# A change to a kernel

A Trainium2 kernel in raw Bass. Each change is traced through the code before it is run; then its result is given, and at the end why.

## The inputs

From the reference program:

~~~python
D_MODEL = 1024
BATCH = 1
SEQ = 512
DEPTH = 1
D_MIX = D_MODEL
GDN_HEADS = 4
GDN_DK = 128
GDN_DV = 128
GDN_CONV = 4
GDN_CHUNK = 64
NSA_HEADS = 8
NSA_KV = 2
NSA_DH = 64
CMP_BLOCK = 32
CMP_STRIDE = 16
CMP_HIDDEN = 128
SEL_BLOCK = 64
SEL_TOPK = 16
WINDOW = 512
SEL_QCHUNK = 32
WIN_QBLOCK = 128
ROPE_THETA = 500000.0
ROPE_DIM = NSA_DH // 4
D_FF = 2816
EPS = 1e-6
NEG = -1e30
BIG = 1e30
W_GDN_QKV = GDN_HEADS * (2 * GDN_DK + GDN_DV)
W_GDN_Z = GDN_HEADS * GDN_DV
W_GDN_A = GDN_HEADS
W_GDN_B = GDN_HEADS
W_NSA_Q = NSA_HEADS * NSA_DH
W_NSA_KV = 2 * NSA_KV * NSA_DH
W_NSA_GATE = 3 * NSA_HEADS
D_IN = W_GDN_QKV + W_GDN_Z + W_GDN_A + W_GDN_B + W_NSA_Q + 3 * W_NSA_KV + W_NSA_GATE
kernel_name = "hybrid_gdn_nsa_macaron_block"
_drawn_inputs = setup_inputs
def setup_inputs(seed: int = 0) -> dict:
    key = jax.random.key(seed)
    ks = jax.random.split(key, 24)
    f32 = jnp.float32
    def nrm(k, shape, scale):
        return jax.random.normal(k, shape, f32) * scale
    def gain(k, shape):
        return 1.0 + 0.02 * jax.random.normal(k, shape, f32)
    dt = jnp.exp(jax.random.uniform(ks[9], (DEPTH, GDN_HEADS), f32) * (jnp.log(0.1) - jnp.log(0.001)) + jnp.log(0.001))
    return {
        "x": jax.random.normal(ks[0], (BATCH, SEQ, D_MODEL), f32),
        "ffn1_norm": gain(ks[1], (DEPTH, D_MODEL)),
        "ffn1_w_gate": nrm(ks[2], (DEPTH, D_MODEL, D_FF), D_MODEL ** -0.5),
        "ffn1_w_up": nrm(ks[3], (DEPTH, D_MODEL, D_FF), D_MODEL ** -0.5),
        "ffn1_w_down": nrm(ks[4], (DEPTH, D_FF, D_MODEL), D_FF ** -0.5),
        "mix_norm": gain(ks[5], (DEPTH, D_MODEL)),
        "w_in": nrm(ks[6], (DEPTH, D_MODEL, D_IN), D_MODEL ** -0.5),
        "gdn_conv_w": nrm(ks[7], (DEPTH, GDN_CONV, W_GDN_QKV), GDN_CONV ** -0.5),
        "gdn_a_log": jnp.log(jax.random.uniform(ks[8], (DEPTH, GDN_HEADS), f32, 1.0, 16.0)),
        "gdn_dt_bias": dt + jnp.log(-jnp.expm1(-dt)),
        "gdn_out_norm": gain(ks[10], (DEPTH, GDN_DV)),
        "cmp_pe_k": nrm(ks[11], (DEPTH, CMP_BLOCK, NSA_DH), 0.1),
        "cmp_w1_k": nrm(ks[12], (DEPTH, CMP_BLOCK * NSA_DH, CMP_HIDDEN), (CMP_BLOCK * NSA_DH) ** -0.5),
        "cmp_w2_k": nrm(ks[13], (DEPTH, CMP_HIDDEN, NSA_DH), CMP_HIDDEN ** -0.5),
        "cmp_pe_v": nrm(ks[14], (DEPTH, CMP_BLOCK, NSA_DH), 0.1),
        "cmp_w1_v": nrm(ks[15], (DEPTH, CMP_BLOCK * NSA_DH, CMP_HIDDEN), (CMP_BLOCK * NSA_DH) ** -0.5),
        "cmp_w2_v": nrm(ks[16], (DEPTH, CMP_HIDDEN, NSA_DH), CMP_HIDDEN ** -0.5),
        "w_out": nrm(ks[17], (DEPTH, D_MIX, D_MODEL), D_MIX ** -0.5),
        "ffn2_norm": gain(ks[18], (DEPTH, D_MODEL)),
        "ffn2_w_gate": nrm(ks[19], (DEPTH, D_MODEL, D_FF), D_MODEL ** -0.5),
        "ffn2_w_up": nrm(ks[20], (DEPTH, D_MODEL, D_FF), D_MODEL ** -0.5),
        "ffn2_w_down": nrm(ks[21], (DEPTH, D_FF, D_MODEL), D_FF ** -0.5),
        "final_norm": gain(ks[22], (D_MODEL,)),
    }
def setup_inputs(seed=0):
    import zlib
    import numpy as np
    out = dict(_drawn_inputs(seed))
    spreads = {}
    factors = {'ffn1_norm': 5.504,
     'mix_norm': 3.997,
     'gdn_out_norm': 6.431,
     'cmp_pe_k': 8.0,
     'cmp_pe_v': 25.089,
     'ffn2_norm': 7.949,
     'final_norm': 7.972}
    for name, (base, spread) in spreads.items():
        noise = np.random.default_rng([zlib.crc32(name.encode()), seed]).standard_normal(out[name].shape)
        drawn = base * np.exp(spread * noise) if base else spread * noise
        out[name] = __import__('jax').numpy.asarray(drawn.astype(out[name].dtype))
    for name, factor in factors.items():
        out[name] = (out[name] * factor).astype(out[name].dtype)
    return out
~~~

## The kernel

This version passes the check below. Parts that the changes do not touch are left out, as marked.

~~~python
from collections import namedtuple
from contextlib import ExitStack
import concourse.bass as bass
from concourse import mybir
from concourse.alu_op_type import AluOpType as ALU
ACT = mybir.ActivationFunctionType
F32 = mybir.dt.float32
F32R = mybir.dt.float32r
BF16 = mybir.dt.bfloat16
AX_X = mybir.AxisListType.X
P = 128
SEQ = 512
D_MODEL = 1024
# ... lines 14 to 20 left out
GDN_HEADS, GDN_DK, CONV_TAPS, CHUNK = 4, 128, 4, 64
NSA_HEADS, NSA_KV, NSA_DH = 8, 2, 64
HPG = NSA_HEADS // NSA_KV
CMP_BLOCK, CMP_STRIDE, CMP_HIDDEN = 32, 16, 128
N_CMP = (SEQ - CMP_BLOCK) // CMP_STRIDE + 1
CMP_PAD = 32
# ... lines 27 to 35 left out
def columns(widths):
    at, out = 0, {}
# ... lines 38 to 47 left out
SLOT = 16 * P
HALF = 8 * P
PARTS = (8, 8, 6)
# ... lines 51 to 59 left out
CMP_STEPS = 4
# ... lines 61 to 73 left out
    for part, tiles in enumerate(PARTS):
# ... lines 75 to 83 left out
def down_pieces(part):
    out, at, half_at = [], sum(PARTS[:part]), 0
    for half, tiles in enumerate(HALVES):
# ... lines 87 to 117 left out
BACK = (["vn0"], ["s0"], ["vn1"], ["s1", "o"])
def gdn_rounds():
    out = []
    for p in range(PAIRS):
        t0, t1 = 2 * p, 2 * p + 1
        rounds = [[(p, "g_arg"), (p, "rb"), (p, "kk")], [], [(p, "c1")]]
        for l in range(1, 6):
            rounds += [[(p, "y%d" % l)], [(p, "t%d" % l), (p, "u%d" % l)] if l < 5 else [(p, "u5")]]
        rounds += [[(t0, "uu"), (t1, "uu")], [(p, "w0"), (p, "w1")]]
        if p == 0:
            rounds[1] += [(p, "kq"), (t0, "k_tok")]
            rounds.insert(2, [(t1, "k_tok"), (t0, "v_tok")])
            rounds[3] += [(t1, "v_tok")]
        else:
# ... lines 132 to 139 stand in the diff
                rounds[r] = rounds[r] + jobs
        out += rounds
    back = [[(TT - 2, n) for n in r] for r in BACK] + [[(TT - 1, n) for n in r] for r in BACK]
    return out + back
# ... lines 144 to 150 stand in the diff
NPAIR = TT * 2 * HPG
T_LAG, PV_LAG = 3, 4
NSLOT = NPAIR + PV_LAG + 1
# ... lines 154 to 159 left out
ZO_SLOT = {10 + h: h for h in range(GDN_HEADS)}
# ... lines 161 to 202 left out
def build(nc, dram, out):
    with ExitStack() as ctx:
        def sb(name, cols, dt=F32, side=None, stack=ctx):
            return stack.enter_context(nc.sbuf_tensor(name, [P, cols], dt, side=side) if side
                                       else nc.sbuf_tensor(name, [P, cols], dt))
        def sem(name):
            return ctx.enter_context(nc.semaphore(name))
# ... lines 210 to 214 left out
        ident_bf = sb("ident_bf", P, BF16)
        neg_causal_bf = sb("neg_causal_bf", P, BF16)
        zero_bf = sb("zero_bf", P, BF16)
# ... lines 218 to 246 left out
        B = {}
# ... lines 248 to 262 left out
        cv = right("cv", 2 * SEQ)[:, :].rearrange("p (b t) -> p b t", b=2)
        vnew = right("vnew", SEQ)[:, :].rearrange("p (h t) -> p h t", h=GDN_HEADS)
        for n in ("lt", "uinv", "tinv", "cm1"):
            B[n] = overlay(n)
        state = right("state", SEQ)[:, :].rearrange("p (h t) -> p h t", h=GDN_HEADS)
        state_dec = right("state_dec", SEQ)[:, :].rearrange("p (h t) -> p h t", h=GDN_HEADS)
# ... lines 269 to 274 left out
        kbg2 = pair_of("kbg2")
        vb2 = pair_of("vb2")
        for n, home in (("decay", h_raw[:, 0, :]), ("qk", h_raw[:, 1, :]), ("cm0", sq_sum[:, :])):
            B[n] = home.rearrange("p (h t) -> p h t", h=GDN_HEADS)
        kdec2 = sq
# ... lines 280 to 287 left out
        c_next = h_raw.rearrange("p b t -> p (b t)")
        kqv = sb("kqv", 12 * SEQ)[:, :].rearrange("p (t s) -> p t s", s=SEQ)
        nq_rot = sb("nq_rot", HPG * SEQ)[:, :].rearrange("p (t s) -> p t s", s=SEQ)
# ... lines 291 to 304 stand in the diff
        l2rms, l2r, gcl = sb("l2rms", 32), sb("l2r", 32), sb("gcl", 32)
        ea = sb("ea", 4)
        small_feat = z[:, 3, :]
# ... lines 308 to 310 left out
        sums = sb("sums", 2 * TT * NSA_HEADS)
        rsum = sb("rsum", 2 * NPAIR)
        fgate = sb("fgate", 2 * NPAIR)
        cmp_max, cmp_sum, cmp_f = sb("cmp_max", 32), sb("cmp_sum", 32), sb("cmp_f", 32)
# ... lines 315 to 324 stand in the diff
            a, b = KEPT_AT[name]
            return consts[:, a:b]
        def param(name):
            a, b = PARAM_AT[name]
            return params[:, a:b]
        ident, tri, ones = const("ident"), const("tri"), const("ones")[:, 0:1]
        norm_w = param("norms").rearrange("p (m k) -> p m k", k=KT)
        conv_w = param("conv_w").rearrange("p (t j) -> p t j", j=CONV_TAPS)
        def other_half(c):
            return slice((1 - c) * CHUNK, (2 - c) * CHUNK)
        def over(col, n):
            return col.unsqueeze(2).to_broadcast([P, col.shape[1], n])
        def per_head(m, heads=GDN_HEADS):
            return m.unsqueeze(1).to_broadcast([P, heads, m.shape[1]])
        def h4(bank):
            return banks[bank][:, :].rearrange("p (h t) -> p h t", h=4)
# ... lines 341 to 353 left out
        consts_bf = sem("consts_bf")
# ... lines 355 to 419 left out
        half_lo = sem("half_lo")
        half_done = sem("half_done")
# ... lines 422 to 428 stand in the diff
        kcvc_mm = sem("kcvc_mm")
        kc_ready = sem("kc_ready")
# ... lines 431 to 433 left out
        cum_mm = sem("cum_mm")
# ... lines 435 to 455 left out
        job_done = sem("job_done")
        neg_g_ready = sem("neg_g_ready")
# ... lines 458 to 470 stand in the diff
        y_copied = sem("y_copied")
        usb_ready = sem("usb_ready")
        wsb_ready = sem("wsb_ready")
        vnew_ready = sem("vnew_ready")
        sdec_ready = sem("sdec_ready")
        state_ready = sem("state_ready")
        o_ready = sem("o_ready")
        o_sq = sem("o_sq")
# ... lines 479 to 497 left out
        def act_square(act, m, k):
# ... lines 499 to 501 left out
            act.activation(sq[:, k % 2, :], x[:, k, :], ACT.Square).then_inc(sq_ready, 1)
        def act_head_square(act, c):
            act.wait_ge(x_landed[c], 16)
            act.activation(SQ_HEAD[c], x[:, 2 * c:2 * c + 2, :], ACT.Square).then_inc(head_sq, 1)
        def dve_head_sum(dve, c):
# ... lines 507 to 509 left out
            dve.tensor_tensor(sq, sq, SQ_HEAD[c], ALU.add).then_inc(head_sum, 1)
        def dve_head_fold(dve):
            dve.wait_ge(head_sum, 3)
            dve.tensor_tensor(sq_sum[:, :], sq[:, 0, :], sq[:, 1, :], ALU.add).then_inc(head_sum, 1)
# ... lines 514 to 555 left out
        def act_r(act, m):
            act.wait_ge(bc_ready, m + 1)
            act.activation(r_sb, banks[7][:, :], ACT.Copy).then_inc(r_ready, 1)
# ... lines 559 to 569 left out
        def act_hb(act, f, b):
# ... lines 571 to 573 left out
            act.activation(hb_hi[:, b], HB_RAW[b], ACT.Copy).then_inc(hb_hi_ready, 1)
# ... lines 575 to 725 left out
        def pe_down(pe, st):
# ... lines 727 to 729 left out
            if st.at < 2:
                pe.wait_ge(post_done, 5 * (st.n - 1 + st.at))
# ... lines 732 to 788 left out
        def dve_last(dve):
            st = FFN[1][-1]
            def add(half, ab):
# ... lines 792 to 818 left out
        def act_last(act):
            st = FFN[1][-1]
            act.activation(root_first, eps_col, ACT.Sqrt)
            def square(half, ab):
# ... lines 823 to 825 left out
                act.activation(sq[:, ab, t], x[:, 2 * st.at + ab, t], ACT.Square).then_inc(last_sq, 1)
            def root(half):
                act.wait_ge(last_ss, half + 1)
                act.activation(rms[:, 2 * half:2 * half + 2], spare_bank(half)[:, 0:2], ACT.Sqrt,
                               scale=1.0 / D_MODEL, bias=eps_col).then_inc(last_rms, 1)
# ... lines 831 to 1043 left out
        def pool_sums(pool, m):
            pool_clear(pool, m)
            for k in range(KT - 2 if m == 3 else KT - 1):
# ... lines 1047 to 1049 left out
                pool.tensor_tensor(sq_sum[:, :], sq_sum[:, :], sq[:, k % 2, :], ALU.add).then_inc(sq_summed, 1)
        def sp_consts(sp):
# ... lines 1052 to 1056 left out
            for c in range(2):
                ch = slice(c * CHUNK, (c + 1) * CHUNK)
                neg, lev = [dram["consts"][ch, CONST_AT[n][0]:CONST_AT[n][1]] for n in COMPACT]
                sp.dma_start(neg_c[ch], neg[:, ch]).then_inc(compact_landed, 16)
# ... lines 1061 to 1074 left out
        def sp_ffn(sp, f):
            steps = FFN[f]
            for i, st in enumerate(steps):
# ... lines 1078 to 1092 left out
                else:
                    here = raw[:, par, 0:2 * st.tiles * P].rearrange("p (o n) -> p o n", o=2)
# ... lines 1095 to 1113 left out
        def sp_cmp(sp, piece):
            cols = half_cols(piece)
            sp.dma_start(raw[:, 0, cols], dram["w1"][piece // 2, :, cols]).then_inc(w1_landed_after(piece)[0], 16)
        def sp_mixer(sp):
# ... lines 1118 to 1140 left out
            for o in range(OUT_STEPS):
# ... lines 1142 to 1145 left out
                here = raw[:, o % 2, :].rearrange("p (b k n) -> p b k n", b=2, k=KT)
                rows = dram["w_out"][o, :, :].rearrange("p (b k n) -> p b k n", b=2, k=KT)
                sp.dma_start(here[:, :, 0:4, :], rows[:, :, 0:4, :]).then_inc(raw_landed[o % 2], 16)
# ... lines 1149 to 1154 left out
        def act_split(act, step, cols=SLOT):
# ... lines 1156 to 1160 left out
            act.activation(w_hi[:, par, 0:cols], raw[:, par, 0:cols], ACT.Copy).then_inc(hi_ready, 1)
# ... lines 1162 to 1168 left out
        def act_half_split(act, n):
# ... lines 1170 to 1176 left out
            act.activation(w_hi[:, 1, c], raw[:, par, c], ACT.Copy).then_inc(half_hi, 1)
# ... lines 1178 to 1183 left out
        def pe_projection(pe):
# ... lines 1185 to 1195 left out
            for m in range(1, FULL_STEPS):
# ... lines 1197 to 1212 left out
                if 1 <= m - 1 <= 4:
                    for ab in range(2):
                        t = 2 * (m - 2) + ab
                        pe.wait_ge(kqv_sq, t + 1)
                        for tt in range(TT):
# ... lines 1218 to 1222 left out
                            for c in range(2):
                                tok = slice(tt * P + c * CHUNK, tt * P + (c + 1) * CHUNK)
# ... lines 1225 to 1227 left out
        def pe_half(pe, n, g):
# ... lines 1229 to 1241 left out
            if n < 2:
                for t, k in V_ORDER[2 * a:2 * b]:
                    if n == 0 and (t, k) == (0, 0):
                        pe.wait_ge(proj_evac, CONV_EVACS)
                    tok, w = slice(t * P, (t + 1) * P), slice((4 * n + k) * 2 * P, (4 * n + k + 1) * 2 * P)
# ... lines 1247 to 1269 left out
        def dve_half_end(dve, n):
# ... lines 1271 to 1273 left out
            if kind == "cmp":
# ... lines 1275 to 1278 left out
                for r in (1, 0):
# ... lines 1280 to 1282 left out
                    dve.tensor_tensor(cmp_in[ab][:, r, :].rearrange("p (n i) -> p n i", i=CMP_STRIDE),
                                      cmp_in[ab][:, 0, :].rearrange("p (n i) -> p n i", i=CMP_STRIDE),
                                      pos[:, i].unsqueeze(1).to_broadcast([P, SEQ // CMP_STRIDE, CMP_STRIDE]),
                                      ALU.add).then_inc(cmp_in_ready, 1)
# ... lines 1287 to 1302 left out
        def dve_rope(dve, r):
            src, dst = rope_source(r)
            dve.wait_ge(proj_evac, CONV_EVACS + r + 1)
            dve.tensor_tensor(dst, src, const("cos"), ALU.mult).then_inc(rope_a, 1)
# ... lines 1307 to 1309 left out
            dve.tensor_tensor(z[:, 2 + r % 2, :], rope_bank(r)[:, :], const("sin"), ALU.mult).then_inc(rope_b, 1)
            dve.wait_ge(rope_a, r + 1)
            dve.wait_ge(rope_b, r + 1)
            dve.tensor_tensor(dst, dst, z[:, 2 + r % 2, :], ALU.add).then_inc(rope_ready, 1)
        def act_projection(act):
            for m in range(FULL_STEPS):
                if m == 2:
                    act.wait_ge(small_t, 1)
                    act.activation(small, banks[5][:, 0:P].rearrange("p (t n) -> p t n", t=TT),
                                   ACT.Copy).then_inc(small_evac, 1)
# ... lines 1320 to 1324 left out
                if FULL_KIND[m] == "conv":
                    for ab in range(2):
                        t = 2 * conv_pair(m) + ab
                        act.wait_ge(conv_step, CONV_TAPS * (t + 1))
                        act.activation(kqv[:, t, :], cv[:, ab, :], ACT.Silu).then_inc(kqv_ready, 1)
                        if t < 2 * GDN_HEADS:
# ... lines 1331 to 1333 left out
                            act.activation(sq[:, ab, :], kqv[:, t, :], ACT.Square).then_inc(kqv_sq, 1)
                if m == 5:
                    act_scalars(act)
        def dve_projection(dve):
            for m in range(FULL_STEPS):
# ... lines 1339 to 1357 left out
                if FULL_KIND[m] == "small":
# ... lines 1359 to 1362 left out
                    for c in range(2):
                        ch = slice(c * CHUNK, (c + 1) * CHUNK)
                        dve.tensor_copy(ident_c[ch], ident[ch, ch]).then_inc(compact_ready, 1)
                        dve.tensor_copy(ident_turned[:, ch], ident[:, other_half(c)]).then_inc(turned_ready, 1)
# ... lines 1367 to 1369 left out
                if m == 2:
                    dve.wait_ge(small_evac, 1)
                    dve.tensor_tensor(tiny["apd"][:, :].rearrange("p (t h) -> p t h", t=TT), small[:, :, 0:4],
                                      per_head(param("dt_bias"), TT), ALU.add).then_inc(tiny_dve, 1)
                if FULL_KIND[m] == "conv":
                    for ab in range(2):
# ... lines 1376 to 1381 left out
                        for j in range(CONV_TAPS):
# ... lines 1383 to 1386 left out
                            else:
                                dve.wait_ge(conv_step, CONV_TAPS * t + j)
                                c = dve.scalar_tensor_tensor(cv[:, ab, :], tap, w, cv[:, ab, :],
                                                             ALU.mult, ALU.add)
# ... lines 1391 to 1393 left out
        def act_scalars(act):
# ... lines 1395 to 1398 left out
            act.activation(tiny["a_abs"][:, :], tiny["apd"][:, :], ACT.Abs).then_inc(tiny_act, 1)
            act.wait_ge(tiny_act, 2)
            act.activation(tiny["a_exp"][:, :], tiny["a_abs"][:, :], ACT.Exp, scale=-1.0).then_inc(tiny_act, 1)
            act.wait_ge(tiny_act, 3)
            act.activation(tiny["a_ln"][:, :], tiny["a_exp"][:, :], ACT.Ln, bias=ones).then_inc(tiny_act, 1)
            act.activation(ea[:, :], param("a_log"), ACT.Exp).then_inc(tiny_act, 1)
            act.activation(sg_exp, small[:, :, 4:32], ACT.Exp, scale=-1.0).then_inc(tiny_act, 1)
        def act_scalars_end(act):
            act.wait_ge(gcl_ready, 1)
# ... lines 1408 to 1413 stand in the diff
            dve.tensor_scalar(tiny["a_max"][:, :], tiny["apd"][:, :], 0.0, None, ALU.max).then_inc(tiny_dve, 1)
            dve.wait_ge(tiny_dve, 3)
            dve.wait_ge(tiny_act, 4)
            dve.tensor_tensor(tiny["a_max"][:, :], tiny["a_max"][:, :], tiny["a_ln"][:, :], ALU.add)\
# ... lines 1418 to 1420 left out
            dve.scalar_tensor_tensor(tt4(tiny["g"][:, :]), tt4(tiny["a_max"][:, :]), -1.0, per_head(ea[:, :], TT),
                                     ALU.mult, ALU.mult).then_inc(tiny_dve, 1)
            dve.wait_ge(tiny_act, 6)
            dve.tensor_scalar(sg_exp, sg_exp, 1.0, None, ALU.add).then_inc(tiny_dve, 1)
            dve.wait_ge(tiny_dve, 6)
            dve.reciprocal(sg, sg_exp).then_inc(tiny_dve, 1)
        def dve_chunk_sums(dve):
            dve.wait_ge(cum_mm, 1)
# ... lines 1429 to 1433 left out
            dve.tensor_tensor(tt4(tiny["rb"][:, :]), tt4(l2r[:, 0:16]), sg[:, :, 0:4], ALU.mult)\
               .then_inc(tiny_dve, 1)
        def dve_scalars_end(dve):
            dve.wait_ge(tiny_dve, 9)
            dve.wait_ge(tiny_act, 7)
            dve.tensor_tensor(tiny["s_kbg"][:, :], tiny["rb"][:, :], tiny["eg"][:, :], ALU.mult)\
               .then_inc(tiny_dve, 1)
            dve.wait_ge(tiny_act, 8)
            dve.tensor_tensor(tiny["s_kd"][:, :], l2r[:, 0:16], tiny["ekd"][:, :], ALU.mult)\
               .then_inc(tiny_dve, 1)
            dve.tensor_scalar(tiny["rqs"][:, :], l2r[:, 16:32], GDN_DK ** -0.5, None, ALU.mult)\
               .then_inc(tiny_dve, 1)
            dve.wait_ge(tiny_dve, 12)
            dve.tensor_tensor(tiny["rq2"][:, :], tiny["rqs"][:, :], tiny["rqs"][:, :], ALU.mult)\
               .then_inc(tiny_dve, 1)
        def pe_scalars(pe):
            pe.wait_ge(tiny_dve, 5)
# ... lines 1451 to 1456 stand in the diff
            pe.wait_ge(*w1_landed_after(piece))
            if piece == 0:
                pe.wait_ge(cmp_in_ready, 4)
                pe.wait_ge(v_evac, TT)
                pe.wait_ge(consts_bf, 3)
                for g in range(2):
                    pe.matmul(banks[2 + g][0:FOLDS * CMP_PAD, 0:2 * P], zero_bf[:, 0:FOLDS * CMP_PAD],
                              ident_bf[:, :].unsqueeze(1).to_broadcast([P, 2, P]), start=True, stop=False)
# ... lines 1465 to 1472 left out
        def act_hid_parts(act):
            act.wait_ge(cmp_done, 2 * CMP_STEPS)
            for g in range(2):
                act.activation(hid_parts[0:FOLDS * CMP_PAD, g, :], banks[2 + g][0:FOLDS * CMP_PAD, 0:2 * P], ACT.Copy).then_inc(hid_parts_ready, 1)
        def pe_hid(pe):
            pe.wait_ge(hid_parts_ready, 2)
            pe.wait_ge(fold_ready, FOLDS)
            for kv in range(2):
                for g in range(2):
                    at = CMP_PAD * (2 * kv + g)
# ... lines 1483 to 1510 left out
        def act_cmp_pt(act, b):
            act.wait_ge(cmp_pt, b + 1)
            act.activation(p_cmp_t[:, 4 * b:4 * b + 4, :], h4(2 + b), ACT.Copy).then_inc(cmp_pt_evac, 1)
        def pe_scalars(pe):
            pe.wait_ge(tiny_dve, 5)
# ... lines 1516 to 1521 stand in the diff
            for g in range(2):
                act.activation(hid_k[:, g * CMP_PAD:g * CMP_PAD + N_CMP],
                               banks[3][:, 2 * P + CMP_PAD * g:2 * P + CMP_PAD * g + N_CMP], ACT.Silu)\
                   .then_inc(hid_ready, 1)
            for g in range(2):
                at = 2 * P + CMP_PAD * (2 + g)
                act.activation(hid_v[:, g, :].rearrange("p (h n) -> p h n", h=HPG)[:, :, 0:N_CMP],
                               per_head(banks[3][:, at:at + N_CMP], HPG), ACT.Silu).then_inc(hid_ready, 1)
# ... lines 1530 to 1540 left out
        def dve_scores(dve):
# ... lines 1542 to 1544 left out
            for g in range(2):
                bank = banks[2 + g][:, :].rearrange("p (t h n) -> p t h n", t=TT, h=HPG)
                dve.tensor_tensor(s_cmp[:, g], bank, neg, ALU.add).then_inc(cmp_dve, 1)
        def act_cmp_exp(act):
            act.wait_ge(cmp_dve, 4)
            act.activation(s_cmp, s_cmp, ACT.Exp).then_inc(cmp_exp, 1)
        def dve_cmp_softmax(dve, i):
# ... lines 1552 to 1561 left out
            elif i == 3:
# ... lines 1563 to 1566 left out
                dve.tensor_reduce(cmp_sum[:, :], flat, AX_X, ALU.add).then_inc(cmp_dve, 1)
# ... lines 1568 to 1590 left out
        def pe_attention(pe, i):
            if i == 0:
                pe.wait_ge(rope_ready, 6)
                pe.wait_ge(consts_bf, 3)
                pe.wait_ge(proj_evac, CONV_EVACS + 10)
            if i == 1:
                pe.wait_ge(state_ready, 2 * TT + 1)
                pe.wait_ge(o_ready, TT)
# ... lines 1599 to 1644 left out
            if i in FAC_SLOT:
                pe.wait_ge(turned_ready, 2)
                for h in FAC_SLOT[i]:
                    pe.wait_ge(on_ready, h + 1)
                    pe.wait_ge(exp_done, 2 * NPAIR - 3 + h)
                    for tt in range(TT):
                        here = slice(tt * P, (tt + 1) * P)
# ... lines 1652 to 1660 left out
        def act_out_piece(act, piece):
# ... lines 1662 to 1667 left out
            act.activation(w_hi[:, par, c], raw[:, par, c], ACT.Copy).then_inc(hi_ready if piece == 3 else piece_hi, 1)
# ... lines 1669 to 1673 left out
        def act_attention(act, i):
            if T_LAG <= i < NPAIR + T_LAG:
# ... lines 1676 to 1680 left out
                act.activation(p_att_t[u % 4][:, 0:n], t_bank(u)[:, 0:n], ACT.Copy).then_inc(pt_evac_a, 1)
# ... lines 1682 to 1693 left out
            if i - PV_LAG in TILE_ENDS:
                t = TILE_ENDS[i - PV_LAG]
                act.wait_ge(pv_done, i - PV_LAG + 1)
                act.activation(h_hi[:, 4:8, t * P:(t + 1) * P],
                               o_bank(t)[:, :].rearrange("p (h t) -> p h t", h=4), ACT.Copy).then_inc(ocat_hi, 1)
            if i in FAC_SLOT:
                for h in FAC_SLOT[i]:
                    act.wait_ge(og_ready, h + 1)
                    act.activation(h_hi[:, h, :], z[:, h, :], ACT.Copy).then_inc(og_hi, 1)
        def dve_attention(dve, i):
# ... lines 1704 to 1729 left out
            if i in ZO_SLOT:
# ... lines 1731 to 1733 left out
                dve.tensor_tensor(o_h, o_h, over(tiny["fac"][:, h:16:4], P), ALU.mult).then_inc(on_ready, 1)
# ... lines 1735 to 1747 left out
            if i - PV_LAG in TILE_ENDS:
                t = TILE_ENDS[i - PV_LAG]
                here = slice(t * P, (t + 1) * P)
                dve.wait_ge(ocat_hi, TILE_AT[t] + 1)
                dve.tensor_tensor(h_lo[:, 4:8, here], o_bank(t)[:, :].rearrange("p (h t) -> p h t", h=4),
                                  h_hi[:, 4:8, here].bitcast(F32), ALU.subtract).then_inc(ocat_lo, 1)
        def pool_scale(pool, i):
            if i < NPAIR:
                n = (ATT_PAIRS[i][0] + 1) * P
                pool.wait_ge(f_ready, 2 * i + 2)
                for g in range(2):
                    u = 2 * i + g
# ... lines 1760 to 1766 stand in the diff
            q = RING_AT[(n, name)] - 3
            if q < 0:
# ... lines 1769 to 1775 stand in the diff
                       "vn0": [(vnew_ready, 2 * t + 1)], "vn1": [(vnew_ready, 2 * t + 2)],
                       "s0": [(state_ready, 2 * t + 2)],
                       "s1": [(state_ready, 2 * t + 3)]}
            for l in range(1, 6):
                emptied["y%d" % l] = [(y_copied, 5 * t + l)]
                emptied["t%d" % l] = [(t_ready, 5 * t + 1 + l)]
                emptied["u%d" % l] = [(u_ready, 6 * t + 1 + l)]
            for which, count in emptied[job]:
                pe.wait_ge(which, count)
        def level_of(name):
            return int(name[1]) if name[0] in "ytu" and name[1:].isdigit() else 0
        def pe_gdn(pe, n, name):
            if name in ("g_arg", "rb", "kk", "kq", "c1") or level_of(name):
                pe_gdn_pair(pe, n, name)
            elif name == "w0":
                pe_gdn_w(pe, n)
            elif name != "w1":
                pe_gdn_tile(pe, n, name)
        def pe_gdn_pair(pe, p, name):
# ... lines 1795 to 1806 left out
            elif name == "c1":
                pe.wait_ge(c_ready, 6 * p + 1)
            elif name[0] == "y":
                pe.wait_ge(c_ready, 6 * p + l + 1)
# ... lines 1811 to 1814 left out
            for q in range(2 * GDN_HEADS):
                tt, h = 2 * p + q // GDN_HEADS, q % GDN_HEADS
                for c in range(2):
                    ch = slice(c * CHUNK, (c + 1) * CHUNK)
                    tok = slice(tt * P + c * CHUNK, tt * P + (c + 1) * CHUNK)
# ... lines 1820 to 1836 left out
                    mm = pe.matmul(o[ch, q, :], a, b, start=True, stop=True)
            mm.then_inc(job_done, 1)
        def pe_gdn_w(pe, p):
            gdn_bank_free(pe, p, "w0")
            gdn_bank_free(pe, p, "w1")
            pe.wait_ge(k_tok_ready, 4 * p + 4)
            pe.wait_ge(u_ready, 6 * p + 6)
            for q in range(2 * GDN_HEADS):
                for c in range(2):
                    ch = slice(c * CHUNK, (c + 1) * CHUNK)
                    mm = pe.matmul(h8(gbank(p, "w%d" % c))[:, q, :], T4["kbg"][q // GDN_HEADS][ch, q % GDN_HEADS, :],
                                   C["uinv"][ch, q, :], start=True, stop=True)
            mm.then_inc(job_done, 1)
        def pe_gdn_tile(pe, tt, name):
            here = slice(tt * P, (tt + 1) * P)
            p, s = tt // 2, tt % 2
            c = int(name[-1]) if name[-1].isdigit() else 0
# ... lines 1854 to 1868 stand in the diff
                     "o": [(qk_ready, p + 1), (vnew_ready, 2 * tt + 2)]}
            for which, count in waits.get(name, []):
                pe.wait_ge(which, count)
            for h in range(GDN_HEADS):
                q = GDN_HEADS * s + h
                scalar = slice(4 * tt + h, 4 * tt + h + 1)
                if name == "v_tok" and tt == 0 and h == 0:
                    pe.wait_ge(kqv_ready, 12)
                if name == "k_tok":
# ... lines 1878 to 1901 stand in the diff
            if name == "g_arg":
                act.wait_ge(darg_ready, n + 1)
                act.activation(C["decay"], C["decay"], ACT.Exp).then_inc(decay_ready, 1)
# ... lines 1905 to 1914 stand in the diff
            elif name in ("w0", "w1"):
                if name == "w0":
# ... lines 1917 to 1931 stand in the diff
                dve_gdn_pair(dve, n, name)
            else:
                dve_gdn_tile(dve, n, name)
        def dve_gdn_pair(dve, p, name):
            b = h8(gbank(p, name))
            l = level_of(name)
            if name == "g_arg":
                dve.wait_ge(neg_g_ready, p + 1)
# ... lines 1940 to 1947 stand in the diff
                dve.tensor_tensor(C["lt"], b, C["lt"], ALU.mult).then_inc(lt_ready, 1)
            elif name == "kq":
                dve.tensor_tensor(C["qk"], b, C["decay"], ALU.mult).then_inc(qk_ready, 1)
            elif name == "c1":
                dve.wait_ge(compact_ready, 2)
                dve.tensor_tensor(C["tinv"], per_q(ident_c), b, ALU.subtract).then_inc(t_ready, 1)
            elif name[0] == "t":
                dve.wait_ge(t_ready, 5 * p + l)
                dve.tensor_tensor(C["tinv"], C["tinv"], b, ALU.subtract).then_inc(t_ready, 1)
            else:
                dve.wait_ge(u_ready, 6 * p + l)
                dve.tensor_tensor(C["uinv"], C["uinv"], b, ALU.subtract).then_inc(u_ready, 1)
        def dve_gdn_tile(dve, tt, name):
            b = h4(gbank(tt, name))
            s = tt % 2
            if name == "k_tok":
                dve.wait_ge(tiny_dve, 11)
                dve.tensor_tensor(T4["kbg"][s], b, over(tcol("s_kbg", tt), P), ALU.mult).then_inc(k_tok_ready, 1)
                dve.tensor_tensor(T4["kdec"][s], b, over(tcol("s_kd", tt), P), ALU.mult).then_inc(k_tok_ready, 1)
            elif name == "v_tok":
                dve.tensor_tensor(T4["vb"][s], b, over(sg[:, tt, 0:4], P), ALU.mult).then_inc(v_tok_ready, 1)
            elif name[:2] == "vn":
# ... lines 1970 to 1975 stand in the diff
        def pool_gdn(pool, n, name):
            here = slice(n * P, (n + 1) * P)
            def below(l):
                if l == 0:
                    pool.wait_ge(lt_ready, n + 1)
                if l >= 2:
                    done(pool, n, "c1" if l == 2 else "y%d" % (l - 2))
                if l == 2:
                    pool.wait_ge(u_ready, 6 * n + 1)
                pool.tensor_tensor(C["cm%d" % (l % 2)], C["lt"], per_q(level_c[:, l, :]), ALU.mult)\
                    .then_inc(c_ready, 1)
            def negated(p):
# ... lines 1988 to 1993 left out
                pool.tensor_tensor(C["decay"], per_q(neg_c), over(pcol(gcl, p), CHUNK), ALU.subtract)\
                    .then_inc(neg_g_ready, 1)
            if name == "g_arg":
                if n == 0:
                    negated(0)
# ... lines 1999 to 2013 stand in the diff
                pool.tensor_tensor(C["uinv"], per_q(ident_c), C["cm0"], ALU.subtract).then_inc(u_ready, 1)
                below(1)
# ... lines 2016 to 2019 left out
            elif name == "u5" and n + 1 < PAIRS:
                negated(n + 1)
# ... lines 2022 to 2029 stand in the diff
            dve.tensor_tensor(tiny["vv"][:, :], tiny["ssq"][:, :], tiny["rq2"][:, :], ALU.mult)\
               .then_inc(fin_dve, 1)
        def dve_gdn_fin(dve):
            dve.wait_ge(fin_act, 1)
            dve.reciprocal(tiny["o_rstd"][:, :], tiny["o_rms"][:, :]).then_inc(fin_dve, 1)
            dve.wait_ge(fin_dve, 2)
            dve.tensor_tensor(tiny["fac"][:, :], tiny["o_rstd"][:, :], tiny["rqs"][:, :], ALU.mult)\
               .then_inc(fin_dve, 1)
        def act_gdn_rms(act):
            act.wait_ge(fin_dve, 1)
            act.activation(tiny["o_rms"][:, :], tiny["vv"][:, :], ACT.Sqrt, scale=1.0 / GDN_DK, bias=eps_col)\
# ... lines 2041 to 2113 left out
        def act_mixer(act):
# ... lines 2115 to 2121 left out
            act.activation(ident_bf[:, :], ident, ACT.Copy).then_inc(consts_bf, 1)
            act.activation(neg_causal_bf[:, :], const("neg_causal"), ACT.Copy).then_inc(consts_bf, 1)
            act.activation(zero_bf[:, :], ident, ACT.Copy, scale=0.0).then_inc(consts_bf, 1)
# ... lines 2125 to 2172 left out
        def pool_mixer(pool):
# ... lines 2174 to 2178 left out
            pool.memset(state, 0.0).then_inc(state_ready, 1)
# ... lines 2180 to 2264 left out
    same = (i // CHUNK) == (j // CHUNK)
# ... lines 2266 to 2272 left out
    half = ROPE_DIM // 2
# ... lines 2274 to 2291 left out
def lay_out(inp, np):
# ... lines 2293 to 2308 left out
        row = 0
        for half, tiles in enumerate(HALVES):
# ... lines 2311 to 2314 left out
    tiles = w_in[:, TILE_COLS].reshape(KT, P, 12, 2, P)
# ... lines 2316 to 2321 left out
    w1 = np.stack([a["cmp_w1_k"][0], a["cmp_w1_v"][0]]).reshape(2, 2, 16, NSA_DH, CMP_HIDDEN)
    w1 = w1.transpose(0, 1, 3, 2, 4).reshape(CMP_STEPS, NSA_DH, SLOT)
# ... lines 2324 to 2359 left out
~~~

## The check

Each version is built for the chip and then run in the instruction-level simulator with its race detector on. The run must end, and the outputs must be finite and agree with the reference within bounds. A version can fail by a data race, a semaphore race, a deadlock, NaN or inf, wrong values, a read of memory that it has not written, or a refusal by the build. The simulator fills memory that was never written with NaN and refuses most reads of bytes that still belong to an earlier tile.

## Change 1, to the kernel above

~~~diff
--- before.py
+++ after.py
@@ -132,8 +132,6 @@
             rounds[8] += [(p, "kq")]
             rounds[9] += [(t0, "k_tok"), (t1, "k_tok")]
             rounds[10] += [(t0, "v_tok"), (t1, "v_tok")]
-        rounds[-4] += [(t0, "g_bc")]
-        rounds[-3] += [(t1, "g_bc")]
         if p:
             back = [[(t0 - 2, n) for n in r] for r in BACK] + [[(t0 - 1, n) for n in r] for r in BACK]
             for r, jobs in enumerate(back):
@@ -144,7 +142,7 @@
 ROUNDS = gdn_rounds()
 JOBS = [j for r in ROUNDS for j in r if j[1] != "w0"]
 JOB_AT = {j: i for i, j in enumerate(JOBS)}
-RING_JOBS = [j for r in ROUNDS for j in r if j[1] != "o"]
+RING_JOBS = [j for r in ROUNDS for j in r]
 RING_AT = {j: i for i, j in enumerate(RING_JOBS)}
 NJ = len(JOBS)
 FOLDS = 3
@@ -291,14 +289,14 @@
         pre = pre_flat.rearrange("p (b t) -> p b t", b=2)
         hid_parts = pre_flat[:, 0:4 * P].rearrange("p (g n) -> p g n", g=2)
         p_cmp_t = pre_flat[:, 0:8 * P].rearrange("p (n t) -> p n t", t=P)
-        qe2 = cv
+        oq2 = cv
         ident_c = sb("ident_c", CHUNK)[:, :]
         ident_turned = sb("ident_turned", P)[:, :]
         fold = sb("fold", CMP_PAD)[:, :]
         small = sb("small", TT * 32)[:, :].rearrange("p (t n) -> p t n", t=TT)
         kc = sb("kc", CMP_PAD)
         hid_k = sb("hid_k", 2 * CMP_PAD)
-        g_last = sb("g_last", 2 * 2 * GDN_HEADS)[:, :].rearrange("p (b h c) -> p b h c", b=2, c=2)
+        e_sums = sb("e_sums", 3 * 16)
         tiny_names = ["apd", "a_abs", "a_exp", "a_ln", "a_max", "g", "eg", "ekd", "rb", "s_kbg", "s_kd", "s_b",
                       "dgl", "ssq", "rqs", "rq2", "vv", "o_rms", "o_rstd", "fac"]
         tiny = {n: sb("t_" + n, 16) for n in tiny_names}
@@ -315,10 +313,9 @@
         B["ysb"] = ysb
         C = {n: eight(ap.rearrange("p h t -> p (h t)")) for n, ap in B.items()}
         T4 = {}
-        for n, ap in (("kbg", kbg2), ("vb", vb2), ("kdec", kdec2), ("qe", qe2)):
+        for n, ap in (("kbg", kbg2), ("vb", vb2), ("kdec", kdec2), ("oq", oq2)):
             T4[n] = [ap[:, i, :].rearrange("p (h t) -> p h t", h=GDN_HEADS) for i in range(2)]
         wt = [eight(kbg2[:, i, :]) for i in range(2)]
-        egbc = [B["lt"], B["cm0"]]
         cmp_in = [pre[:, :, 0:SEQ], s_cmp.rearrange("p g t h n -> p g (t h n)")]
         banks = [ctx.enter_context(nc.psum_tensor(f"bank{i}", [P, SEQ], F32)) for i in range(8)]
         def const(name):
@@ -422,7 +419,7 @@
         cmp_in_ready = sem("cmp_in_ready")
         cmp_scaled = sem("cmp_scaled")
         cmp_done = sem("cmp_done")
-        g_last_ready = sem("g_last_ready")
+        e_ready = sem("e_ready")
         hid_ready = sem("hid_ready")
         small_t = sem("small_t")
         small_f = sem("small_f")
@@ -458,13 +455,12 @@
         k_tok_ready = sem("k_tok_ready")
         v_tok_ready = sem("v_tok_ready")
         darg_ready = sem("darg_ready")
-        egbc_ready = sem("egbc_ready")
         decay_ready = sem("decay_ready")
         decay_k_ready = sem("decay_k_ready")
         decay_b_ready = sem("decay_b_ready")
         lt_ready = sem("lt_ready")
         qk_ready = sem("qk_ready")
-        qe_ready = sem("qe_ready")
+        oq_ready = sem("oq_ready")
         c_ready = sem("c_ready")
         t_ready = sem("t_ready")
         u_ready = sem("u_ready")
@@ -1408,6 +1404,8 @@
             act.activation(tiny["eg"][:, :], gcl[:, 0:16], ACT.Exp).then_inc(tiny_act, 1)
             act.wait_ge(tiny_dve, 8)
             act.activation(tiny["ekd"][:, :], tiny["dgl"][:, :], ACT.Exp).then_inc(tiny_act, 1)
+            act.wait_ge(cum_mm, 2)
+            act.activation(e_sums[:, :], banks[7][:, 0:48], ACT.Exp).then_inc(e_ready, 1)
         def dve_scalars(dve):
             dve.wait_ge(tiny_act, 1)
             dve.reciprocal(l2r[:, :], l2rms[:, :]).then_inc(tiny_dve, 1)
@@ -1451,6 +1449,14 @@
             pe.matmul(banks[6][:, 288:304], tri, tiny["g"][:, :], start=True, stop=True)
             pe.matmul(banks[6][:, 304:320], const("chunk_ones"), tiny["g"][:, :], start=True, stop=True)\
               .then_inc(cum_mm, 1)
+            for c in range(2):
+                inside = const("chunk_ones")[:, c * CHUNK:c * CHUNK + 1]
+                pe.matmul(banks[7][:, 16 * c:16 * (c + 1)], inside.to_broadcast([P, P]), tiny["g"][:, :],
+                          start=True, stop=True)
+            for c in range(2):
+                ch = slice(c * CHUNK, (c + 1) * CHUNK)
+                mm = pe.matmul(banks[7][other_half(c), 32:48], tri[:, ch], tiny["g"][:, :], start=True, stop=True)
+            mm.then_inc(cum_mm, 1)
         def pe_cmp(pe, piece):
             c, part = piece // 2, piece % 2
             kv, par = c // 2, c % 2
@@ -1516,6 +1522,14 @@
             pe.matmul(banks[6][:, 288:304], tri, tiny["g"][:, :], start=True, stop=True)
             pe.matmul(banks[6][:, 304:320], const("chunk_ones"), tiny["g"][:, :], start=True, stop=True)\
               .then_inc(cum_mm, 1)
+            for c in range(2):
+                inside = const("chunk_ones")[:, c * CHUNK:c * CHUNK + 1]
+                pe.matmul(banks[7][:, 16 * c:16 * (c + 1)], inside.to_broadcast([P, P]), tiny["g"][:, :],
+                          start=True, stop=True)
+            for c in range(2):
+                ch = slice(c * CHUNK, (c + 1) * CHUNK)
+                mm = pe.matmul(banks[7][other_half(c), 32:48], tri[:, ch], tiny["g"][:, :], start=True, stop=True)
+            mm.then_inc(cum_mm, 1)
         def act_hid(act):
             act.wait_ge(hid_mm, 1)
             act.wait_ge(pads_set, 4)
@@ -1760,7 +1774,7 @@
                     pool.tensor_scalar(p_att[u % 6][:, 0:n], p_att[u % 6][:, 0:n], fgate[:, u:u + 1], None,
                                        ALU.mult).then_inc(scaled, 1)
         def gbank(tt, name):
-            return 4 + RING_AT[(tt, name)] % 3 if name != "o" else 7
+            return 4 + RING_AT[(tt, name)] % 3
         def done(eng, tt, name):
             eng.wait_ge(job_done, JOB_AT[(tt, name)] + 1)
         def gdn_bank_free(pe, n, name):
@@ -1769,7 +1783,7 @@
                 return
             t, job = RING_JOBS[q]
             emptied = {"k_tok": [(k_tok_ready, 2 * t + 2)], "v_tok": [(v_tok_ready, t + 1)],
-                       "g_arg": [(darg_ready, t + 1)], "g_bc": [(egbc_ready, t + 1)],
+                       "g_arg": [(darg_ready, t + 1)], "o": [(o_ready, t + 1)],
                        "rb": [(decay_b_ready, t + 1)], "kk": [(lt_ready, t + 1)],
                        "kq": [(qk_ready, t + 1)], "c1": [(t_ready, 5 * t + 1)],
                        "uu": [(usb_ready, t + 1)], "w0": [(wsb_ready, 2 * t + 1)], "w1": [(wsb_ready, 2 * t + 2)],
@@ -1854,15 +1868,11 @@
             ch = slice(c * CHUNK, (c + 1) * CHUNK)
             o = h4(gbank(tt, name))
             o_acc = h4(7)
-            if name != "o":
-                gdn_bank_free(pe, tt, name)
-            if name == "vn0":
-                pe.wait_ge(consts_bf, 3)
-                if tt:
-                    pe.wait_ge(o_ready, tt)
-                pe.matmul(o_acc, zero_bf[:, :], per_head(ident_bf[:, :]), start=True, stop=False)
+            gdn_bank_free(pe, tt, name)
+            if name == "vn0" and tt:
+                pe.wait_ge(oq_ready, GDN_HEADS * tt)
             waits = {"uu": [(u_ready, 6 * p + 6), (v_tok_ready, tt + 1)],
-                     "vn0": [(wsb_ready, 2 * p + 2), (state_ready, 2 * tt + 1), (qe_ready, tt + 1)],
+                     "vn0": [(wsb_ready, 2 * p + 2), (state_ready, 2 * tt + 1), (e_ready, 1)],
                      "vn1": [(state_ready, 2 * tt + 2)],
                      "s0": [(vnew_ready, 2 * tt + 1)],
                      "s1": [(vnew_ready, 2 * tt + 2)],
@@ -1878,24 +1888,22 @@
                     mm = pe.transpose(o[:, h, :], kqv[:, h, here], ident)
                 elif name == "v_tok":
                     mm = pe.transpose(o[:, h, :], kqv[:, 8 + h, here], ident)
-                elif name == "g_bc":
-                    mm = pe.matmul(o[:, h, :], tiny["g"][:, scalar].to_broadcast([P, P]), tri,
-                                   start=True, stop=True)
                 elif name == "uu":
                     for i in range(2):
                         half = slice(i * CHUNK, (i + 1) * CHUNK)
                         mm = pe.matmul(o[half, h, :], C["uinv"][half, q, :], T4["vb"][s][half, h, :],
                                        start=True, stop=True)
                 elif name[:2] == "vn":
-                    pe.matmul(o_acc[other_half(c), h, :], T4["qe"][s][:, h, ch], state[:, h, :], start=False, stop=False)
+                    tok = slice(tt * P + c * CHUNK, tt * P + (c + 1) * CHUNK)
+                    pe.matmul(o_acc[other_half(c), h, :], kqv[:, 4 + h, tok], state[:, h, :], start=True, stop=True)
                     mm = pe.matmul(o[ch, h, :], wt[c][:, q, :], state[:, h, :], start=True, stop=True)
                 elif name in ("s0", "s1"):
                     mm = pe.matmul(o[:, h, :], T4["kdec"][s][ch, h, :], vnew[ch, h, :], start=True, stop=True)
                 else:
                     for i in range(2):
                         half = slice(i * CHUNK, (i + 1) * CHUNK)
-                        mm = pe.matmul(o_acc[other_half(i), h, :], C["qk"][half, q, :], vnew[half, h, :],
-                                       start=False, stop=h == GDN_HEADS - 1)
+                        mm = pe.matmul(o[other_half(i), h, :], C["qk"][half, q, :], vnew[half, h, :],
+                                       start=True, stop=True)
             mm.then_inc(job_done, 1)
         def act_gdn(act, n, name):
             here = slice(n * P, (n + 1) * P)
@@ -1905,10 +1913,15 @@
             elif name[0] == "y":
                 done(act, n, name)
                 act.activation(C["ysb"], h8(gbank(n, name)), ACT.Copy).then_inc(y_copied, 1)
-            elif name == "g_bc":
+            elif name == "vn1":
                 done(act, n, name)
-                act.wait_ge(c_ready, 6 * (n // 2) + 6)
-                act.activation(egbc[n % 2], h4(gbank(n, name)), ACT.Exp).then_inc(egbc_ready, 1)
+                if n >= 2:
+                    act.wait_ge(o_ready, n - 1)
+                    act.wait_ge(o_sq, GDN_HEADS * (n - 1))
+                for h in range(GDN_HEADS):
+                    c = 32 + 4 * n + h
+                    act.activation(T4["oq"][n % 2][:, h, :], h4(7)[:, h, :], ACT.Copy, scale=e_sums[:, c:c + 1])\
+                       .then_inc(oq_ready, 1)
             elif name == "uu":
                 done(act, n, name)
                 act.activation(T4["vb"][n % 2], h4(gbank(n, name)), ACT.Copy).then_inc(usb_ready, 1)
@@ -1917,15 +1930,13 @@
                     done(act, n, "w1")
                 act.activation(wt[int(name[1])], h8(gbank(n, name)), ACT.Copy).then_inc(wsb_ready, 1)
             elif name == "o":
-                done(act, n, name)
-                act.activation(kqv[:, 8:12, here], h4(7), ACT.Copy).then_inc(o_ready, 1)
                 act.wait_ge(o_ready, n + 1)
                 for h in range(GDN_HEADS):
                     c = 4 * n + h
-                    act.activation(T4["qe"][n % 2][:, h, :], kqv[:, 8 + h, here], ACT.Square,
+                    act.activation(T4["oq"][n % 2][:, h, :], kqv[:, 8 + h, here], ACT.Square,
                                    accum_out=tiny["ssq"][:, c:c + 1]).then_inc(o_sq, 1)
         def dve_gdn(dve, n, name):
-            if name[0] == "y" or name in ("uu", "w0", "w1", "o", "g_bc"):
+            if name[0] == "y" or name in ("uu", "w0", "w1"):
                 return
             done(dve, n, name)
             if name in ("g_arg", "rb", "kk", "kq", "c1") or level_of(name):
@@ -1940,8 +1951,6 @@
                 dve.tensor_tensor(C["decay"], b, C["decay"], ALU.add).then_inc(darg_ready, 1)
             elif name == "rb":
                 dve.wait_ge(decay_k_ready, p + 1)
-                if p:
-                    dve.wait_ge(qe_ready, 2 * p)
                 dve.tensor_tensor(C["lt"], b, C["decay"], ALU.mult).then_inc(decay_b_ready, 1)
             elif name == "kk":
                 dve.wait_ge(decay_b_ready, p + 1)
@@ -1970,6 +1979,10 @@
                 ch = slice(int(name[2]) * CHUNK, (int(name[2]) + 1) * CHUNK)
                 dve.wait_ge(usb_ready, tt + 1)
                 dve.tensor_tensor(vnew[ch], T4["vb"][s][ch], b[ch], ALU.subtract).then_inc(vnew_ready, 1)
+            elif name == "o":
+                dve.wait_ge(oq_ready, GDN_HEADS * (tt + 1))
+                here = slice(tt * P, (tt + 1) * P)
+                dve.tensor_tensor(kqv[:, 8:12, here], T4["oq"][s], b, ALU.add).then_inc(o_ready, 1)
             else:
                 dve.wait_ge(sdec_ready, 2 * tt + int(name[1]) + 1)
                 dve.tensor_tensor(state, state_dec, b, ALU.add).then_inc(state_ready, 1)
@@ -1999,15 +2012,6 @@
                 pool.wait_ge(decay_ready, n + 1)
                 pool.tensor_tensor(C["decay"], C["decay"], over(pcol(l2r, n), CHUNK), ALU.mult)\
                     .then_inc(decay_k_ready, 1)
-            elif name == "g_bc":
-                pool.wait_ge(egbc_ready, n + 1)
-                if n >= 2:
-                    pool.wait_ge(sdec_ready, 2 * n - 2)
-                pool.tensor_copy(g_last[:, n % 2], egbc[n % 2].rearrange("p h (c t) -> p h c t", c=2)
-                                 [:, :, :, CHUNK - 1]).then_inc(g_last_ready, 1)
-                if n >= 2:
-                    pool.wait_ge(o_sq, 4 * (n - 1))
-                pool.tensor_tensor(T4["qe"][n % 2], kqv[:, 4:8, here], egbc[n % 2], ALU.mult).then_inc(qe_ready, 1)
             elif name == "kk":
                 below(0)
                 pool.wait_ge(c_ready, 6 * n + 1)
@@ -2022,8 +2026,9 @@
             elif name in ("vn0", "vn1"):
                 c = int(name[2])
                 pool.wait_ge(state_ready, 2 * n + c + 1)
-                pool.wait_ge(g_last_ready, n + 1)
-                pool.tensor_tensor(state_dec, state, g_last[:, n % 2, :, c:c + 1].to_broadcast(
+                pool.wait_ge(e_ready, 1)
+                at = 16 * c + 4 * n
+                pool.tensor_tensor(state_dec, state, e_sums[:, at:at + 4].unsqueeze(2).to_broadcast(
                     [P, GDN_HEADS, GDN_DK]), ALU.mult).then_inc(sdec_ready, 1)
         def dve_gdn_rms(dve):
             dve.wait_ge(o_sq, 4 * TT)
~~~

### Trace

1. The diff in order.
 - `rounds[-4]` and `rounds[-3]` lose `g_bc`.
 - `RING_JOBS` now includes `o`.
 - `qe2` becomes `oq2` (still `cv`), `g_last` (32 columns) becomes `e_sums` (48 columns), and the `egbc` overlays on `lt` and `cm0` go.
 - Semaphores: `e_ready` and `oq_ready` replace `g_last_ready`, `qe_ready` and `egbc_ready`.
 - `act_scalars_end` gains an Exp of `banks[7][:, 0:48]`. `pe_scalars` (both identical definitions) gains four matmuls into bank 7 and a second `cum_mm` increment.
 - `gbank` puts `o` on the ring of banks 4 to 6, and `emptied` gains `o`.
 - `pe_gdn_tile`: no zeroing matmul. The q part goes raw to bank 7, the qk part to the ring bank.
 - ACT `vn1` scales bank 7 into `oq`. DVE `o` adds. ACT `o` squares.
 - DVE `rb` loses its `qe_ready` wait. Pool loses `g_bc` and reads `e_sums`.

2. Values of `e_sums`. The lhsT `inside.to_broadcast([P, P])` is column 0 or 64 of `chunk_ones`, which is 1 on the tokens of chunk c, so columns 0:16 and 16:32 hold each chunk's total g on all partitions. Pool reads `at = 16 * c + 4 * n`, four heads, at most 16+12+3 = 31. For 32:48, lhsT is `tri[:, ch]` (K=128, M=64), so the running sum of token c*64+m lands on partition m of `other_half(c)`. The q product uses `o_acc[other_half(c), h, :]`, the same swapped halves, and the scale column `32 + 4 * n + h` is at most 47. All 48 columns are written on both halves before the Exp. The g sums are not positive, since g is minus a softplus times an exponential, so Exp stays at most 1.

3. Algebra of the output. Formerly (q·exp(g)) times state accumulated with qk times vnew. Now q times state is scaled per output row and the second product added. Each output partition is one token, so the factor commutes. `rqs` is still applied in `fac`. The results agree up to rounding.

4. PSUM flags. Every new matmul has `start=True, stop=True` and nothing accumulates. The Trainium skill's page on PSUM says `first_mm` clears bits, not data, over the bank and quadrants. Earlier heads' columns therefore keep their data when the next head starts. This closes.

5. Does the removal of the qe waits leave bank 7 exposed between tiles? `vn0` of tile tt writes it after `pe.wait_ge(oq_ready, GDN_HEADS * tt)`: 4 for tile 1, 8 for tile 2, 12 for tile 3. ACT increments four times per tile after each head's read. Tile 0 waits `(e_ready, 1)`, so the Exp has read bank 7 first. ACT reads only after `done(act, n, "vn1")`, when both halves are complete, since matmuls complete in program order. Closed.

6. `oq` buffers. Tile 0 writes `cv[:, 0]`. Its last conv reader, the Silu, is ordered through `kqv_ready` 12, PE and `job_done`. DVE adds after `oq_ready` 4(tt+1). ACT squares into the same buffer after `o_ready` n+1, so the DVE read is over. Tile 2 rewrites buffer 0 after `o_ready` 1 and `o_sq` 4, tile 3 buffer 1 after 2 and 8. The `o_sq` increments come from jobs earlier on ACT's queue, and those jobs already waited for these `o_ready` counts, which DVE raises, so there is no self-block.

7. The ring, by hand. The end of pair 0 is y5, u5, uu0, uu1, w0, w1, then pair 1 round 0: g_arg, rb, kk, vn0(0).
 - g_arg needs uu1 emptied, rb needs w0, kk needs w1, vn0 needs g_arg (`darg_ready` 2, fed by Pool's `negated(1)` at u5).
 - Round 1: s0 needs rb, `decay_b_ready` 2. Round 2: c1 needs kk, vn1 needs vn0.
 - Round 3: y1 needs s0 (`state_ready` 2), s1 needs c1, o needs vn1 (`vnew_ready` 2).
 - Round 4: t1 needs y1, u1 needs s1, and vn0(1) needs o, `o_ready` 1.
 DVE's o needs `oq_ready` 4, which ACT produces in round 2. ACT copies y1 before it blocks on `o_ready` 1 in round 3. No cycle.

8. The tail: vn0(2) needs uu3, s0 needs w0, vn1 needs w1, s1 needs vn0, o(2) needs s0 (`state_ready` 6), vn0(3) needs vn1(2), s0(3) needs s1(2), vn1(3) needs o(2) by `o_ready` 3, s1(3) needs vn0(3), o(3) needs s0(3). Every release lies earlier in all queues. Attention step 1 waits `state_ready` 9 and `o_ready` 4, which cover the ring bank and, through `oq_ready`, bank 7.

9. Is `lt` unprotected in pair 1 without the `qe_ready` wait? Its old readers in pair 0 are Pool's `below` products, up to `c_ready` 6. PE's y5 waits `c_ready` 6 and DVE's `done` on rb of pair 1 is later than y5. Rewriting `cm0` in `below(0)` follows `lt_ready` 2, which follows PE's y4 of pair 0. Closed.

10. Pool's `state_dec` write waits `state_ready` 2n+c+1, so DVE's previous read is over. `e_sums` is ordered by `e_ready` 1. For raw q, `kqv[:, 4 + h, tok]` is written by Silu, and PE already waited `kqv_ready` 12 at the first v_tok. Its lifetime now reaches vn1 of tile 3. Attention past step 0 waits for the state, and no printed line writes tiles 4 to 7 of `kqv` again.

11. DVE's o writes `kqv[:, 8:12, here]`. The v_tok transposes that read it are earlier on PE than job o. The later in-place scale by `fac` depends on `o_sq`, hence on `o_ready`. Its operands are one SBUF and one PSUM tensor, legal for VectorE. Pool touches only SBUF. ACT's scale is a `[P, 1]` pointer in SBUF, which the engine takes. Space grows by 16 columns, 64 bytes.

12. `cum_mm` is raised twice by PE, in order; DVE waits for 1 and ACT for 2, so neither wait can be met by a wrong increment. `tiny_act` counts are unchanged, since the Exp raises `e_ready`.

13. Does another user hold bank 7 when `pe_scalars` writes it? Printed users are the norm broadcast read by `act_r`, and the GDN output. The rope, projection and V bank choices are left out, so a conflict cannot be shown there. This is the residual risk.

14. Weighing: no printed line gives a fault. The riskiest new access is the reuse of bank 7 for the e sums and then the raw q product, closed by `(e_ready, 1)` and `pe.wait_ge(oq_ready, GDN_HEADS * tt)`. Ring order and values also close. The forecast is a pass, with doubt left for the unseen bank 7 users at the time of `pe_scalars`.

Verdict before the run: it passes the check (chance of passing: 81 in 100).

### Result

The version passed the check. It also gave the right result on a Trainium2 chip.

## Why change 1 passed

A near version failed with a data race:

~~~text
PsumBankConflict: PSUM bank conflict (core 0): PE WRITE(bank7) and the earlier PE WRITE(bank7) both use PSUM bank 7, partitions 0-31, and nothing orders them: the earlier instruction is PE instruction #2703 and engine PE is only synchronized with PE instructions through #2652. PSUM collision: two Tensor Engine matmuls from different row tiles (stationary operands at SBUF partitions 0 and 64, tiling mode 64x128) write the same PSUM bank quadrant (partitions 0-127 and 0-127) without ordering. The PE array runs different row tiles of one tiling mode concurrently; on trn2 this is NRT error 1004 (PSUM_COLLISION) at 4 or more fp32 columns per matmul and silently wrong sums at 1-2 columns.
[cut]
~~~

From that version to this one:

~~~diff
--- before.py
+++ after.py
@@ -1451,6 +1451,6 @@
               .then_inc(cum_mm, 1)
             for c in range(2):
-                ch = slice(c * CHUNK, (c + 1) * CHUNK)
-                pe.matmul(banks[7][:, 16 * c:16 * (c + 1)], ones[ch].to_broadcast([CHUNK, P]), tiny["g"][ch, :],
+                inside = const("chunk_ones")[:, c * CHUNK:c * CHUNK + 1]
+                pe.matmul(banks[7][:, 16 * c:16 * (c + 1)], inside.to_broadcast([P, P]), tiny["g"][:, :],
                           start=True, stop=True)
             for c in range(2):
@@ -1524,6 +1524,6 @@
               .then_inc(cum_mm, 1)
             for c in range(2):
-                ch = slice(c * CHUNK, (c + 1) * CHUNK)
-                pe.matmul(banks[7][:, 16 * c:16 * (c + 1)], ones[ch].to_broadcast([CHUNK, P]), tiny["g"][ch, :],
+                inside = const("chunk_ones")[:, c * CHUNK:c * CHUNK + 1]
+                pe.matmul(banks[7][:, 16 * c:16 * (c + 1)], inside.to_broadcast([P, P]), tiny["g"][:, :],
                           start=True, stop=True)
             for c in range(2):
~~~

The easiest place to break was the new `pe_scalars` block, where several matmuls write bank 7 with no wait between them. The Trainium skill's PSUM page says different row tiles may not access one bank at the same time and that software must order them; the message names the bank quadrant.

The near version used `ones[ch]` and `tiny["g"][ch, :]`. Its stationary operands held 64 rows, starting at partitions 0 and 64, and both matmuls wrote partitions 0-127 of bank 7. These are the row tiles the message names, in mode 64x128. Separate columns, 0:16 and 16:32, do not help.

Here `inside = const("chunk_ones")[:, c * CHUNK:c * CHUNK + 1]` with `tiny["g"][:, :]` contracts all 128 rows. The zeros of `chunk_ones` select the chunk, so the sums are the same and no two row tiles exist. The `tri[:, ch]` matmuls and the raw q products also use 128 rows.

Job `o` still has 64-row operands, but `o[other_half(i), h, :]` sends each row half to its own 64 partitions, so the two never share a quadrant. `pe_scalars` is defined twice alike; the later definition is the live one.

The trace in hindsight. The forecast was right. Two size counts are false, without effect on the result: step 1 gives `g_last` 32 columns, but `2 * 2 * GDN_HEADS` is 16, so with `e_sums` at 48 the space grows by 32 columns, 128 bytes per partition, not the 16 columns and 64 bytes of step 11. Steps 5 to 8 decided it: their waits and ring releases recount correctly, including `(e_ready, 1)`, the `oq_ready` counts 4, 8 and 12, and `o(2)` waiting for `state_ready` 6. The gap is the row-tile rule. Step 2 noted K=128 for `tri[:, ch]` only as a matter of values, step 4 tested flags only, and no step asked whether 64-row operands meet in one bank quadrant, in `pe_scalars` or in job `o`. Step 10, on later writers of `kqv`, and step 13, on other users of bank 7, rested on left-out lines; the simulator pass found no fault there.

To carry over. When a change adds matmuls that share a PSUM bank, write down each stationary operand's start partition and row count beside the output's quadrants: two different row tiles of one tiling mode may not write one bank quadrant unordered, even at disjoint columns.
